# A change to a kernel

A Trainium2 kernel in Tile. Each change is traced through the code before it is run; then its result is given, and at the end why.

## The inputs

From the reference program:

~~~python
D_MODEL = 1024
BATCH = 1
SEQ = 128
DEPTH = 2
DEC_BATCH = 1
DEC_SEQ = 1024
PAST_LEN = 128
GRID_W = 64
EPS = 1e-6
D_CONV = 512
CONV_K = 31
NA_HEADS = 8
HEAD_DIM = 64
D_ATT = NA_HEADS * HEAD_DIM
NA_ROWS = 8
NA_COLS = 16
NA_QCB = 16
NA_KCB = NA_QCB + NA_COLS
ATT_SCALE = HEAD_DIM ** -0.5
Q_BLOCK = 128
D_IN_EVEN = 3 * D_CONV + 4 * D_ATT
SPLITS_EVEN = (D_CONV, 2 * D_CONV, 3 * D_CONV, 3 * D_CONV + D_ATT, 3 * D_CONV + 2 * D_ATT, 3 * D_CONV + 3 * D_ATT)
D_POOL = D_MODEL
POOL_WINDOWS = (2, 4, 8, 16)
POOL_GROUPS = 4
POOL_GD = D_POOL // POOL_GROUPS
kernel_name = 'hybrid_conv_natten_pool_diffusion_step'
_drawn_inputs = setup_inputs
def setup_inputs(seed: int = 0) -> dict:
    key = jax.random.key(seed)
    ks = jax.random.split(key, 32)
    def nrm(k, shape, s):
        return jax.random.normal(k, shape, jnp.float32) * s
    d = D_MODEL
    return {
        'x_prompt': nrm(ks[0], (BATCH, SEQ, d), 1.0),
        'x_sample': nrm(ks[1], (DEC_BATCH, DEC_SEQ, d), 1.0),
        'cache_k_0': nrm(ks[2], (DEC_BATCH, PAST_LEN, NA_HEADS, HEAD_DIM), 1.0),
        'cache_v_0': nrm(ks[3], (DEC_BATCH, PAST_LEN, NA_HEADS, HEAD_DIM), 1.0),
        'c': nrm(ks[4], (DEC_BATCH, d), 1.0),
        'c_ctx': nrm(ks[5], (d,), 1.0),
        'norm_g_0': 1.0 + nrm(ks[6], (d,), 0.02),
        'w_ada_0': nrm(ks[7], (d, 3 * d), 0.5 * d ** -0.5),
        'b_ada_0': nrm(ks[8], (3 * d,), 0.02),
        'w_in_0': nrm(ks[9], (d, D_IN_EVEN), d ** -0.5),
        'conv_w_0': nrm(ks[10], (CONV_K, D_CONV), CONV_K ** -0.5),
        'conv_b_0': nrm(ks[11], (D_CONV,), 0.01),
        'conv_ln_g_0': 1.0 + nrm(ks[12], (D_CONV,), 0.02),
        'conv_ln_b_0': nrm(ks[13], (D_CONV,), 0.01),
        'q_norm_0': 1.0 + nrm(ks[14], (HEAD_DIM,), 0.02),
        'k_norm_0': 1.0 + nrm(ks[15], (HEAD_DIM,), 0.02),
        'rpb_0': nrm(ks[16], (NA_HEADS, 2 * NA_ROWS - 1, 2 * NA_COLS - 1), 0.1),
        'w_out_0': nrm(ks[17], (D_CONV + D_ATT, d), (D_CONV + D_ATT) ** -0.5),
        'norm_g_1': 1.0 + nrm(ks[18], (d,), 0.02),
        'w_ada_1': nrm(ks[19], (d, 3 * d), 0.5 * d ** -0.5),
        'b_ada_1': nrm(ks[20], (3 * d,), 0.02),
        'w_in_1': nrm(ks[21], (d, 2 * D_POOL), d ** -0.5),
        'pool_w_1': nrm(ks[22], (POOL_GROUPS, POOL_GD, POOL_GD), POOL_GD ** -0.5),
        'pool_scale_1': 1.0 + nrm(ks[23], (D_POOL,), 0.02),
        'w_out_1': nrm(ks[24], (D_POOL, d), D_POOL ** -0.5),
    }
def setup_inputs(seed=0):
    import zlib
    import numpy as np
    out = dict(_drawn_inputs(seed))
    spreads = {}
    factors = {'cache_k_0': 7.048,
     'cache_v_0': 5.5,
     'norm_g_0': 2.836,
     'conv_b_0': 8.0,
     'conv_ln_g_0': 8.0,
     'conv_ln_b_0': 38.186,
     'q_norm_0': 8.0,
     'k_norm_0': 3.024,
     'rpb_0': 200.0,
     'norm_g_1': 8.0,
     'b_ada_1': 4.28,
     'pool_scale_1': 68.002}
    for name, (base, spread) in spreads.items():
        noise = np.random.default_rng([zlib.crc32(name.encode()), seed]).standard_normal(out[name].shape)
        drawn = base * np.exp(spread * noise) if base else spread * noise
        out[name] = jnp.asarray(drawn.astype(out[name].dtype))
    for name, factor in factors.items():
        out[name] = (out[name] * factor).astype(out[name].dtype)
    return out
~~~

## The kernel

This version passes the check below. Parts that the changes do not touch are left out, as marked.

~~~python
from collections import deque
from contextlib import ExitStack
import numpy as np
import concourse.bass as bass
import concourse.tile as tile
from concourse import mybir
from concourse.masks import make_identity
F32 = mybir.dt.float32
F32R = mybir.dt.float32r
AF = mybir.ActivationFunctionType
ALU = mybir.AluOpType
AX = mybir.AxisListType
P = 128
EPS = 1e-6
NEG = -1e30
D = 1024
G = 384
SLOT = 1536
WUNIT = 1024
V_C, V_CC, V_NG, V_BA, V_CB, V_LG, V_LB, V_PS, V_QN, V_KN = 0, 8, (16, 48), (24, 56), 80, 84, 88, 92, 100, 101
# ... lines 21 to 24 left out
def body(tc, A, O):
    nc = tc.nc
    with ExitStack() as ctx:
        const = ctx.enter_context(tc.tile_pool(name="const", bufs=1))
        wp = ctx.enter_context(tc.tile_pool(name="wp", bufs=2))
# ... lines 30 to 34 left out
def _body(tc, nc, A, O, const, wp, arena, tmpp, smp, psp):
    ve, se, gp, te, sy = nc.vector, nc.scalar, nc.gpsimd, nc.tensor, nc.sync
# ... lines 37 to 40 left out
    def slot(i, dtype=F32, name="s"):
        return arena.tile([P, SLOT], dtype, tag=f"S{i}", bufs=1, name=nm(name))
    def bank(tag):
        return psp.tile([P, 512], F32, tag=tag, bufs={"mm": 4, "tp": 2, "cv": 2}[tag], name=nm(tag))
# ... lines 45 to 54 left out
    def f(ap):
        return ap.bitcast(F32)
# ... lines 57 to 69 left out
    for r0, src, n in (
        (V_C, A["c"][0], 8), (V_CC, A["c_ctx"], 8), (V_NG[0], A["norm_g_0"], 8), (V_BA[0], A["b_ada_0"], 24),
    ):
        (se if r0 == V_CC else sy).dma_start(rows[r0 : r0 + n, :P], src.rearrange("(r p) -> r p", p=P))
    XS = (12, 13, 14, 15, 17, 19, 20, 12, 13)
    def x_src(t):
        return A["x_prompt"][0] if t == 8 else A["x_sample"][0, t * P : (t + 1) * P, :]
# ... lines 77 to 80 left out
    def rstd_of(ss, n, scale, width=1):
# ... lines 82 to 93 left out
        se.activation(slot(18, name="junk")[:, :D], xt[t], AF.Square, accum_out=ss)
# ... lines 95 to 100 left out
    V = const.tile([P, NV], F32, name="V")
# ... lines 102 to 109 left out
    ve.tensor_scalar(sc.rearrange("p k c -> p c k"), cu.rearrange("p (c k) -> p c k", c=2), 0.5, None, ALU.mult)
    vq = const.tile([P, 12], F32, name="vq")
    qn8, lgh, lbh = vq[:, 0:1], vq[:, 1:5], vq[:, 5:9]
    kn = V[:, V_KN : V_KN + 1]
# ... lines 114 to 116 left out
    late = [
        (rows2[r0 - NV0 : r0 - NV0 + n, :P], src.rearrange("(r p) -> r p", p=P))
        for r0, src, n in (
# ... lines 120 to 123 left out
    for r0, src in ((V_QN, A["q_norm_0"]), (V_KN, A["k_norm_0"])):
        late.append((
            rows2[r0 - NV0 : r0 - NV0 + 1, :P].rearrange("o (a d) -> o a d", a=2),
            src.unsqueeze(0).unsqueeze(0).broadcast_to([1, 2, 64]),
        ))
    late.append((knb, A["k_norm_0"].unsqueeze(0).broadcast_to([P, 64])))
    late.append((cwn[:31, :], A["conv_w_0"]))
    def late_vectors():
        ps = bank("tp")
        te.transpose(out=ps[:, : NV - NV0], in_=rows2[: NV - NV0, :P], identity=ident[: NV - NV0, : NV - NV0])
        ve.tensor_copy(V[:, NV0:], ps[:, : NV - NV0])
        ve.tensor_scalar(qn8, V[:, V_QN : V_QN + 1], 0.125, None, ALU.mult)
        ve.tensor_scalar(lgh, V[:, V_LG : V_LG + 4], 0.5, None, ALU.mult)
        ve.tensor_scalar(lbh, V[:, V_LB : V_LB + 4], 0.5, None, ALU.mult)
        ps = bank("tp")
        for c in range(4):
            te.transpose(out=ps[:, c * 32 : c * 32 + 31], in_=cwn[:31, c * P : (c + 1) * P], identity=ident[:31, :31])
        ve.tensor_scalar(convw[:, :, :31], ps[:, :P].rearrange("p (c k) -> p c k", c=4)[:, :, :31], 0.5, None, ALU.mult)
    def split(raw, n=WUNIT, c=256):
        hi = wp.tile([P, WUNIT], F32R, tag="whi", bufs=4, name=nm("whi"))
        lo = wp.tile([P, WUNIT], F32R, tag="wlo", bufs=4, name=nm("wlo"))
        se.copy(hi[:, :n], raw[:, :n])
        ve.tensor_tensor(lo[:, :n], raw[:, :n], f(hi[:, :n]), ALU.subtract)
        return hi.rearrange("p (k c) -> p k c", c=c), lo.rearrange("p (k c) -> p k c", c=c)
    W0_AT = {1: ((0, 0),), 2: ((0, 1), (1, 0)), 3: ((1, 1),)}
    def load_raw0(c, u):
        wi = A["w_in_0"]
        mem = slot((18, 20)[c], name="raw")[:, :WUNIT] if u else None
        return load_raw([wi[:, c * P : (c + 1) * P], wi[:, 512 + c * P : 512 + (c + 1) * P]], (4 * u,), mem)[0]
    def load_raw(srcs, at=None, mem=None):
        raws = []
        if srcs and srcs[0].shape[1] == 512:
            for k0 in range(0, srcs[0].shape[0] // P, 2):
                raw = wp.tile([P, WUNIT], F32, tag="raw", bufs=2, name=nm("raw"))
                sy.dma_start(raw.rearrange("p (k c) -> p k c", c=512), srcs[0][k0 * P : (k0 + 2) * P, :].rearrange("(k p) c -> p k c", p=P))
                raws.append((raw, WUNIT, 512))
            return raws
        nk = srcs[0].shape[0] // P if srcs else 0
        for k0 in at or range(0, nk, 4):
# ... lines 163 to 165 left out
            for s in srcs:
                w = s.shape[1]
                sy.dma_start(
# ... lines 169 to 172 left out
            raws.append((raw, n * 256))
# ... lines 174 to 188 left out
    def bg(ns):
        owed[0] += ns
        i = 0
        while owed[0] > 0 and i < len(streams):
            v = next(streams[i], 0)
# ... lines 194 to 200 left out
    def bg_until(cond):
        while streams and not cond():
            if next(streams[0], 0) == 0:
                del streams[0]
    def dma_later(dst, src):
        with tc.issue_after(last["x"]):
            last["d"] = sy.dma_start(dst, src)
    SH = [const.tile([P, 8, 2], F32, name=f"SH{l}") for l in range(2)]
    SC = [const.tile([P, 8, 2], F32, name=f"SC{l}") for l in range(2)]
    gsc = [tc.dram_tile([2, D], F32, name=f"gsc{l}") for l in range(2)]
    def fin_shift(l, dst, src, k0, n):
        b = V[:, V_BA[l] + k0 : V_BA[l] + k0 + n].unsqueeze(2).broadcast_to([P, n, 2])
        ve.tensor_tensor(dst[:, k0 : k0 + n, :], src, b, ALU.add)
    def fin_scale(l, dst, src, k0, n):
        b = V[:, V_BA[l] + 8 + k0 : V_BA[l] + 8 + k0 + n].unsqueeze(2).broadcast_to([P, n, 2])
        g = V[:, V_NG[l] + k0 : V_NG[l] + k0 + n].unsqueeze(2).broadcast_to([P, n, 2])
        ve.tensor_tensor(dst[:, k0 : k0 + n, :], src, b, ALU.add)
        ve.scalar_tensor_tensor(dst[:, k0 : k0 + n, :], dst[:, k0 : k0 + n, :], 1.0, g, ALU.add, ALU.mult)
    WAS = (0, 1, 2, 3, 4, 5, 6, 7, 8, 9, 10, 11, 16, 21, 22, 23)
    ads = [const.tile([P, P], F32, name=f"ads{i}") for i in range(2)]
    for t in ads:
        gp.memset(t, 0.0)
# ... lines 223 to 226 left out
    for m in range(4):
        for t in X_AT.get(m, ()):
            norm_x(t)
        for c, u in W0_AT.get(m, ()):
            first_w[c, u] = split(*load_raw0(c, u))
        for kh in range(2):
            for x in range(2):
                t = slot(WAS[4 * m + 2 * kh + x], name="wada")[:, :D].rearrange("p (k c) -> p k c", c=256)
                c0 = x * D + m * 256
                sy.dma_start(t, A["w_ada_0"][kh * 512 : (kh + 1) * 512, c0 : c0 + 256].rearrange("(k p) c -> p k c", p=P))
                wt[m, kh, x] = t
                if m and late:
                    sy.dma_start(*late.pop(0))
    def ada0(m):
        adp = bank("cv")
# ... lines 242 to 252 left out
        adt = bank("cv")
# ... lines 254 to 259 left out
    def ada_strips(l, col, n, fin):
        st = {}
        def step(k):
            w = slot(ADS[st_i[0] % len(ADS)], name="wad")[:, : 4 * n]
            st_i[0] += 1
            dma_later(w, A[f"w_ada_{l}"][k * P : (k + 1) * P, col : col + 4 * n])
            if k == 0:
                st["b"] = bank("tp")
            for q in range(4):
                r = 32 * q
                te.matmul(
                    st["b"][r : r + 2, :n], sc[:, k, :], w[:, q * n : (q + 1) * n],
                    start=(k == 0), stop=(k == 7), tile_position=(0, r),
                )
            if k == 7:
                fin(st["b"])
        for k in range(8):
            adq.append(lambda k=k: step(k))
    st_i = [0]
    def ada_steps(n=None):
        while adq and n != 0:
            adq.popleft()()
            n = None if n is None else n - 1
    def ada_cols(l, b, c0):
        t = tmp("adr")
        gp.memset(t[:98, :G], 0.0)
        for r in range(0, P, 32):
            ve.tensor_copy(t[r : r + 2, :G], b[r : r + 2, :G])
        o = bank("tp")
        for i in range(3):
            te.transpose(out=o[:, i * P : i * P + 98], in_=t[:98, i * P : (i + 1) * P], identity=ident[:98, :98])
        for q in range(4):
            i = 0
            while i < 3 and c0 + 3 * q + i < 16:
                c = c0 + 3 * q + i
                m = min(3 - i, 8 - c % 8)
                src = o[:, :G].rearrange("p (i x) -> p i x", i=3)[:, i : i + m, 32 * q : 32 * q + 2]
                if c < 8:
                    fin_shift(l, SH[l], src, c, m)
                else:
                    fin_scale(l, SC[l], src, c - 8, m)
                i += m
    def ada_gate(l, b, n, q0, a0):
        r, hb = tmp("gr"), tmp("gb")
        g0 = 0
        for q in range(q0, 4):
            a = a0 if q == q0 else 0
            p = slice(32 * q, 32 * q + 2)
            src = A[f"b_ada_{l}"][2 * D + g0 : 2 * D + g0 + n - a]
            sy.dma_start(hb[p, a:n], src.unsqueeze(0).broadcast_to([2, n - a]))
            ve.tensor_tensor(r[p, a:n], b[p, a:n], hb[p, a:n], ALU.add)
            ve.tensor_scalar(r[p, a:n], r[p, a:n], 0.5, None, ALU.mult)
            sy.dma_start(gsc[l][:, g0 : g0 + n - a], r[p, a:n])
            g0 += n - a
    def ada_rest():
# ... lines 315 to 317 left out
        ada_strips(0, 2 * D, 256, lambda b: ada_gate(0, b, 256, 0, 0))
        ada_strips(1, 0, G, lambda b: ada_cols(1, b, 0))
        ada_strips(1, 4 * G, G, fin11)
    def load_gates(l):
        gt = {}
        for c in range(2):
            for hf in range(2):
                gt[c, hf] = gtile(2 * c + hf)
                sy.dma_start(gt[c, hf], gsc[l][c : c + 1, hf * 512 : (hf + 1) * 512].broadcast_to([P, 512]))
        return gt
    def make_h(g, src, l, hs, then=None):
        for k in range(8):
            if then and k % 2 == 0:
                ada0(k // 2)
            b = bank("tp" if k % 2 == 0 or then else "cv")
            for i in range(3):
                te.transpose(out=b[:, i * P : (i + 1) * P], in_=src[i][:, k * P : (k + 1) * P], identity=ident)
            hi, lo = hsl(hs, 0, k, g), hsl(hs, 1, k, g)
            t = tmp("h")
            for a, e, c in ((0, G, 0),) if g < 2 else ((0, 256, 0), (256, G, 1)):
                s, o = SC[l][:, k, c : c + 1], SH[l][:, k, c : c + 1]
                se.activation(t[:, a:e], b[:, a:e], AF.Identity, bias=o, scale=s)
            ve.tensor_copy(hi, t[:, :G])
            (ve if k % 2 else gp).tensor_tensor(lo, t[:, :G], f(hi), ALU.subtract)
            if then:
                then(k)
    def hslots(ids):
        return [
            tuple(slot(i, F32R, "h").rearrange("p (k t) -> p k t", t=G) for i in ids[2 * kh : 2 * kh + 2]) for kh in range(2)
# ... lines 347 to 353 left out
    vs = tc.dram_tile([D, 512], F32, name="vscr")
    y0d = tc.dram_tile([9 * P, D], F32, name="y0scr")
# ... lines 356 to 359 left out
    zc, za, qkn = {}, {}, {}
    ut = {}
    def silu2(ps, out, n=G):
        th = tmp("th")
        se.activation(th[:, :n], ps, AF.Tanh, scale=0.5)
        ve.scalar_tensor_tensor(out, th[:, :n], 1.0, ps, ALU.add, ALU.mult)
    NPTS = (6, 14, 15, 15)
    ready, done, accs = {}, [], {}
    def pool_tap(c, g, k):
        u = ut[c]
        if g not in zc:
            zc[g] = slot(18 + g, name="zc").rearrange("p (k t) -> p k t", t=G)
        z = zc[g][:, c, :]
        w = convw[:, c, k : k + 1]
        pr = z if k == 0 else gr[:, 1200 + (k % 2) * 400 : 1200 + (k % 2) * 400 + G]
        for off, n, o in PIECES[g]:
            src = u[:, off + k : off + k + n]
            if k == 0:
                se.activation(pr[:, o : o + n], src, AF.Identity, bias=V[:, V_CB + c : V_CB + c + 1], scale=w)
            else:
                se.activation(pr[:, o : o + n], src, AF.Copy, scale=w)
        if k:
            gp.tensor_tensor(z, z, pr, ALU.add)
    def tap(c, g, k):
        u = ut[c]
        if k == NPTS[c]:
            accs[c, g] = bank("cv")
        z = zc[g][:, c, :]
        for off, n, o in PIECES[g]:
            src = u[:, off + k : off + k + n]
            acc = accs[c, g][:, o : o + n]
            zp = z[:, o : o + n]
            ve.scalar_tensor_tensor(
                zp if k == 30 else acc, src, convw[:, c, k : k + 1], zp if k == NPTS[c] else acc, ALU.mult, ALU.add
            )
    def conv_stream():
        seq = [(c, g) for c in range(4) for g in range(3)]
        ahead = 0
        for i, (c, g) in enumerate(seq):
            while ready.get(c, 0) < min(3, g + 2):
# ... lines 400 to 403 left out
            for k in range(NPTS[c], 31):
                tap(c, g, k)
                if i + 1 < len(seq) and ahead < NPTS[seq[i + 1][0]] and ready.get(seq[i + 1][0], 0) >= min(3, seq[i + 1][1] + 2):
# ... lines 407 to 409 left out
            if g == 2:
                done.append(c)
    normed = []
    def ln_stream():
        for g in range(3):
            for v in layer_norm(g):
                yield v
            normed.append(g)
    def layer_norm(g):
        st, bs = {}, []
        def stats_in(i):
            b = bank("tp")
            for c in range(4):
                te.transpose(out=b[:, c * P : (c + 1) * P], in_=zc[g][:, c, i * P : (i + 1) * P], identity=ident)
            bs.append(b)
        def stats(i):
            b = bs.pop(0)
# ... lines 427 to 431 left out
            ve.tensor_scalar(mr, mv[:, 0:1], r, -1.0, ALU.mult, ALU.mult)
            y = gtile(i)
            se.activation(y, b, AF.Identity, bias=mr, scale=r)
            st[i] = y
        def act_in(c):
            b = bank("tp")
            for i in range(3):
                te.transpose(out=b[:, i * P : (i + 1) * P], in_=st[i][:, c * P : (c + 1) * P], identity=ident)
            bs.append(b)
        def act(c):
            b = bs.pop(0)
            x2 = tmp("x2")
            se.activation(x2[:, :G], b[:, :G], AF.Identity, bias=lbh[:, c : c + 1], scale=lgh[:, c : c + 1])
            th = tmp("th")
            se.activation(th[:, :G], x2[:, :G], AF.Tanh)
            ve.scalar_tensor_tensor(zc[g][:, c, :], th[:, :G], 1.0, x2[:, :G], ALU.add, ALU.mult)
# ... lines 448 to 461 left out
    def p_ab(c):
        def glu(c, g, pa_, pb_):
            if g == 0:
                ut[c] = slot(US[c], name="u")[:, :UW] if c < 3 else gr[:, :UW]
                gp.memset(ut[c][:, 0:15], 0.0)
                gp.memset(ut[c][:, 1039:1054], 0.0)
                gp.memset(ut[c][:, 1182:1197], 0.0)
            th = tmp("th")
            se.activation(th[:, :G], pb_[:, :G], AF.Tanh, scale=0.5)
            for a, n, d in ((0, G, 15 + g * G),) if g < 2 else ((0, 256, 15 + 768), (256, P, 1054)):
                ve.scalar_tensor_tensor(ut[c][:, d : d + n], th[:, a : a + n], 1.0, pa_[:, a : a + n], ALU.add, ALU.mult)
            ready[c] = g + 1
        def fn(W):
            for g in range(3):
                if c == 0 and g == 0:
                    bs = [(units[x], bank("mm"), bank("mm")) for x in range(2)]
# ... lines 478 to 486 left out
                elif c != 1 or g:
                    pa_, pb_ = bank("mm"), bank("mm")
# ... lines 489 to 497 left out
    def p_v(vb):
        def fn(W):
            for t in range(0, 9, 2):
                b = bank("mm")
# ... lines 502 to 504 left out
                if t == 8:
                    se.copy(VP[:, vb * 256 : (vb + 1) * 256], b[:, :256])
                else:
                    s = tmp("vst")
                    se.copy(s, b)
                    se.dma_start(
# ... lines 511 to 515 left out
            if vb == 1:
                se.dma_start(O[3][0], VP.rearrange("p (h d) -> p h d", d=64))
# ... lines 518 to 520 left out
    def p_qk(pr):
        def fn(W):
# ... lines 523 to 526 left out
            for t in range(0, 9, 2):
                n = min(2, 9 - t)
                b = bank("mm")
# ... lines 530 to 532 left out
                se.activation(sq[:, : n * 256], b[:, : n * 256], AF.Square)
                ss = small(4 * n, "ssq")
                ve.tensor_reduce(ss, sq[:, : n * 256].rearrange("p (h d) -> p h d", d=64), AX.X, ALU.add)
                r = rstd_of(ss, 64, 1.0 / 64, 4 * n)
                for i in range(n):
                    tt = t + i
                    if (tt // 3, pr // 2) not in qkn:
                        qkn[tt // 3, pr // 2] = slot(12 + (tt // 3) * 2 + pr // 2, name="qk").rearrange("p (t c) -> p t c", c=512)
                    ve.tensor_tensor(
# ... lines 542 to 544 left out
                        ALU.mult,
                    )
                if t == 8:
                    s = tmp("kst")
                    gp.tensor_tensor(
# ... lines 550 to 552 left out
                        ALU.mult,
                    )
                    gp.dma_start(O[2][0, :, 2 * pr : 2 * pr + 2, :], s[:, :P].rearrange("p (h d) -> p h d", d=64))
                bg(3200)
        return fn
    def p_gb(blk):
        def fn(W):
            if blk == 0:
                bg_until(lambda: len(done) >= 3)
                streams.append(ln_stream())
            for s in range(2):
                for g in range(3):
                    if g not in za:
                        za[g] = slot(21 + g, name="za").rearrange("p (k t) -> p k t", t=G)
                    b = bank("mm")
                    chain_ws(b[:, :G], W, s * P, h0, g)
                    silu2(b[:, :G], za[g][:, 2 * blk + s, :])
                    bg(1500)
        return fn
    def p_ga(W0, W1):
        for g in range(3):
            for i in range(4):
                b = bank("mm")
                chain_ws(b[:, :G], (W0, W1)[i // 2], (i % 2) * P, h0, g)
                bg(1500)
                bg_until(lambda: len(normed) > g)
                t2 = tmp("t2")
# ... lines 580 to 589 stand in the diff
        t = slot(16, name="neg")
        gp.memset(t[:, :1440], NEG)
        dma_later(TB.rearrange("a b c d e -> (a b) (c d e)"), t[:, :1440])
        rp = A["rpb_0"]
        cs = 3 * 8 * 15 * 32
        def fill(jt, cq, n, w0, dw, i0, di):
            dst = bass.AP(TB.tensor, TB.offset + cq * cs + jt * 3840 + w0, [[32, 120], [cs + dw, n], [1, 16]])
            src = bass.AP(rp.tensor, rp.offset + i0, [[31, 120], [di, n], [1, 16]])
            sy.dma_start(dst, src)
        fill(0, 0, 8, 0, 0, 15, -1)
        fill(0, 8, 8, 0, 1, 7, 0)
        fill(1, 0, 16, 0, 1, 7, 0)
        fill(2, 0, 8, 8, 1, 7, 0)
        fill(2, 8, 8, 16, 0, 7, -1)
    EX = tc.dram_tile([8, 16, 3, 8, 256], F32, name="texp")
    def bias_windows():
        for m in range(8):
            sy.dma_start(
                EX[m].rearrange("q j h k -> (q j h) k"),
                TB[:, :, :, 7 - m : 15 - m, :].rearrange("q j h r w -> (q j h) (r w)"),
            )
    hold = {}
# ... lines 612 to 616 left out
    def bias_init(hf):
        for e in range(2):
            bias[hf, e] = slot(BS[hf][e], name="bias").rearrange("p (j k) -> p j k", k=512)
            win = bias[hf, e][:, :, 128:512] if hf == 0 else bias[hf, e][:, :, 0:384]
            cx = bias[hf, e][:, :, 0:128] if hf == 0 else bias[hf, e][:, :, 384:512]
            (gp if hf else ve).memset(win, NEG)
            (gp if hf else ve).memset(cx, 0.0)
    def bias_load(pr, hf):
        runs = ((0, 5), (5, 6), (6, 7), (7, 8)) if hf == 0 else ((0, 1), (1, 2), (2, 3), (3, 4), (4, 8))
        for e in range(2):
            h = 2 * pr + e
            for a, b in runs:
                off = 128 + RS[0][a] * 32 if hf == 0 else (RS[1][a] - 4) * 32
                m = 7 - DR0[hf][a]
                sy.dma_start(
# ... lines 632 to 644 left out
                dma_later(d[:, : 32 - rot, :], s[:, rot:, :])
                dma_later(d[:, 32 - rot :, :], s[:, :rot, :])
    def v_windows():
        for j in range(4):
            sy.dma_start(
                vwd[j, 0:4].rearrange("x (r w) c -> (x r) (w c)", r=4),
                vs.rearrange("(g w) c -> g w c", w=64)[:, CB[j] : CB[j] + 32, :].rearrange("g w c -> g (w c)"),
            )
    def v_load(pr):
        vw = {}
        for jj in range(2):
            x = VS[pr % 2][jj]
            t = (slot(x, name="vw") if x is not None else gr_tile())[:, :1280].rearrange("p (x c) -> p x c", c=P)
            sy.dma_start(t, vwd[2 * jj : 2 * jj + 2, :, :, pr * P : (pr + 1) * P].rearrange("j x m c -> m (j x) c"))
            for j in range(2):
                vw[2 * jj + j] = [t[:, 5 * j + x, :] for x in range(5)]
        return vw
    qkT = {}
    H = (slice(0, 64), slice(64, 128))
    def prep(pr):
        st = {}
# ... lines 666 to 698 stand in the diff
            se.copy(hv, cx)
# ... lines 700 to 709 stand in the diff
            g = a // G
            m = min(n, (g + 1) * G - a)
            out.append((za[g][:, c, a - g * G : a - g * G + m], m))
            a, n = a + m, n - m
        return out
    def scores(step):
        pr, hf, j0 = step
        qh, ql, kh, kl, _ = qkT[pr]
        o = 0 if hf == 0 else 512
        ps, sts = [], []
        def matmuls(i):
            j = j0 + i
            bs = [bank("mm"), bank("mm")]
            qo = slice(hf * 512 + j * P, hf * 512 + (j + 1) * P)
            for n, (q, k) in enumerate(((qh, kh), (qh, kl), (ql, kh))):
                for e in range(2):
                    kv = k[H[e], o : o + 1024].rearrange("p (r c) -> p r c", c=64)[:, :, CB[j] : CB[j] + 32]
                    te.matmul(bs[e].rearrange("p (r c) -> p r c", c=32), q[H[e], qo], kv, start=(n == 0), stop=(n == 2))
            ps.append(wp.tile([P, 2, 512], F32, tag="whi", bufs=4, name=nm("p")))
            sts.append(small(8, "st"))
            for e in range(2):
                ve.tensor_tensor_reduce(
                    out=ps[i][:, e, :], in0=bs[e], in1=bias[hf, e][:, JT[j], :], scale=-1.0, scalar=3e38, op0=ALU.add, op1=ALU.min,
                    accum_out=sts[i][:, e : e + 1],
                )
        def exp(i, e):
            p, st = ps[i][:, e, :], sts[i]
            se.activation(p, p, AF.Exp, bias=st[:, e : e + 1], scale=-1.0, accum_out=st[:, 2 + e : 3 + e])
        def norm(i):
            st = sts[i]
            ve.reciprocal(st[:, 4:6], st[:, 2:4])
            for e in range(2):
                gp.tensor_scalar(ps[i][:, e, :], ps[i][:, e, :], st[:, 4 + e : 5 + e], 0.0, ALU.mult, ALU.add)
        return matmuls, exp, norm, ps
    def turn(tb, p):
        for x in range(4):
            te.transpose(out=tb[:, x * P : (x + 1) * P], in_=p[:, x * P : (x + 1) * P], identity=ident)
    def values(step, pts, vw):
        pr, hf, j0 = step
        ob = bank("cv")
        order = (4, 0, 1, 2) if hf == 0 else (1, 2, 3, 4)
        for i in range(2):
            for n, x in enumerate(order):
                for e in range(2):
                    te.matmul(
                        ob[64 * e : 64 * e + 64, i * P : (i + 1) * P], vw[j0 + i][x][:, 64 * e : 64 * e + 64],
                        pts[i][:, e, n * P : (n + 1) * P], start=(n == 0), stop=(n == 3),
                    )
        def gate():
            r = 0
            for zp, m in za_tok(pr, hf * 512, 512):
                nr = m // 64
                zv = zp.rearrange("p (r c) -> p r c", c=64)[:, :, 16 * j0 : 16 * j0 + 32].rearrange("p r (j c) -> p r j c", j=2)
                ov = ob[:, : 2 * P].rearrange("p (j r c) -> p r j c", j=2, c=16)[:, r : r + nr, :, :]
                ve.tensor_tensor(zv, ov, zv, ALU.mult)
                r += nr
        return gate
    def prompt_attention(pr):
# ... lines 768 to 774 stand in the diff
            for e in range(2):
                ve.tensor_reduce(st[:, e : e + 1], bs[e][:, :P], AX.X, ALU.max)
# ... lines 777 to 801 stand in the diff
            bias_init(0)
# ... lines 803 to 809 stand in the diff
                hold["V"] = v_load(0)
    def first_scores():
        mm, ex, norm, ps = hold["S"] = scores(STEPS[0])
        for i in range(2):
            mm(i)
# ... lines 815 to 829 stand in the diff
        E = mybir.EngineType
        with tc.manual_schedule(engines={E.PE, E.Activation, E.DVE}):
            attention_steps()
# ... lines 833 to 863 stand in the diff
                gate()
            if s == n - 1:
# ... lines 866 to 900 stand in the diff
        hi = [slot(i, F32R, "wrh").rearrange("p (k c) -> p k c", c=512) for i in ids[:3]]
        lo = [slot(i, F32R, "wrl").rearrange("p (k c) -> p k c", c=512) for i in ids[3:]]
        rvs = []
        def load(k0):
            raw = wp.tile([P, WUNIT], F32, tag="raw", bufs=2, name=nm("raw"))
            rvs.append(raw.rearrange("p (k c) -> p k c", c=512))
            sy.dma_start(rvs[-1], A[f"w_out_{l}"][k0 * P : (k0 + 2) * P, 512:1024].rearrange("(k p) c -> p k c", p=P))
        for k0 in range(0, 2 * ahead, 2):
            load(k0)
        yield hi, lo
        for k0 in range(0, 8, 2):
            rv = rvs[k0 // 2]
            for k in (k0, k0 + 1):
                if k % 2 and l:
                    se.copy(hi[k // 3][:, k % 3, :], rv[:, k - k0, :])
                else:
                    gp.tensor_scalar(hi[k // 3][:, k % 3, :], rv[:, k - k0, :], 1.0, 0.0, ALU.mult, ALU.add)
                ve.tensor_tensor(lo[k // 3][:, k % 3, :], rv[:, k - k0, :], f(hi[k // 3][:, k % 3, :]), ALU.subtract)
            if k0 + 2 * ahead < 8:
                load(k0 + 2 * ahead)
            yield hi, lo
    def zsplit(zt, t, ids):
# ... lines 923 to 932 stand in the diff
            for i, (p, q) in enumerate(((0, 0), (0, 1), (1, 0))):
                te.matmul(b[:, c0 : c0 + n], zs[p][:, k, :], WL[k // 2][q][:, k % 2, c0 : c0 + n], start=(k == 0 and i == 0), stop=(k == 7 and i == 2))
        return b
    def out_right(zs, WR):
        b = bank("mm")
        for k in range(8):
            for i, (p, q) in enumerate(((0, 0), (0, 1), (1, 0))):
                te.matmul(b, zs[p][:, k, :], WR[q][k // 3][:, k % 3, :], start=(k == 0 and i == 0), stop=(k == 7 and i == 2))
        return b
    def add_gated(y, b, hf, gate):
        t = tmp("og")
        ve.tensor_tensor(t, b, gate, ALU.mult)
        yv = y[:, hf * 512 : (hf + 1) * 512]
# ... lines 946 to 968 stand in the diff
            s2 = small(2, "ss2")
            for hf in range(2):
                j = tmp("junk")
                se.activation(j, y[:, hf * 512 : (hf + 1) * 512], AF.Square, accum_out=s2[:, hf : hf + 1])
            ss = small(1, "ss")
            ve.tensor_tensor(ss, s2[:, 0:1], s2[:, 1:2], ALU.add)
            r = rstd_of(ss, D, 1.0 / D)
            ve.tensor_scalar(y, y, r, None, ALU.mult)
            xn.append(y)
            if t % 3 == 2:
                g = t // 3
                h1[g] = hslots(H1S[g])
                make_h(g, xn, 1, h1)
                xn = []
    def out1(WL, WR, gate, z1):
        pend = None
        for t in range(9):
            y = slot((17, 16, 0, 1)[t % 4], name="y")[:, :D]
            sy.dma_start(y, y0d[t * P : (t + 1) * P, :])
            zs = zsplit(z1, t, ((19, 22), (13, 15))[t % 2])
            c = 1 if t == 8 else 0
            if t < 8:
                add_gated(y, out_left(zs, WL), 0, gate[c, 0])
                add_gated(y, out_right(zs, WR), 1, gate[c, 1])
                gp.dma_start(O[1][0, t * P : (t + 1) * P, :], y)
            else:
                for a, n in ((512, 512), (0, 256), (256, 256)):
                    b = out_right(zs, WR) if a == 512 else out_left(zs, WL, a, n)
                    o = tmp("og")
                    yv = y[:, a : a + n]
                    ve.tensor_tensor(o[:, :n], b[:, a % 512 : a % 512 + n], gate[c, a // 512][:, a % 512 : a % 512 + n], ALU.mult)
                    ve.tensor_tensor(yv, yv, o[:, :n], ALU.add)
                    sy.dma_start(O[0][0, :, a : a + n], yv)
    Z1S = ((20, 4), (23, 5), (8, 9))
    UPS = (0, 1)
    DS = ((2, 3), (6, 7))
# ... lines 1005 to 1007 left out
    def p_u(gi_):
        def fn(W):
            w = 2 << gi_
            for s in range(2):
                u = slot(UPS[s], name="up")[:, :PUW]
                gp.memset(u[:, 0:PU0], 0.0)
                gp.memset(u[:, PU0 + 1024 : PU1], 0.0)
                gp.memset(u[:, PU1 + P : PUW], 0.0)
                for g in range(3):
                    b = bank("mm")
                    chain_ws(b[:, :G], W, s * P, h1, g)
                    if g < 2:
                        se.copy(u[:, PU0 + g * G : PU0 + (g + 1) * G], b[:, :G])
                    else:
                        se.copy(u[:, PU0 + 768 : PU0 + 1024], b[:, :256])
                        se.copy(u[:, PU1 : PU1 + P], b[:, 256:G])
                    bg(2500)
                hi, lo = (slot(i, F32R, "d")[:, : 3 * G] for i in DS[s])
                dd[s] = (hi, lo)
                streams.append(pool_stream(u, hi, lo, w))
        return fn
    def pool_stream(u, hi, lo, w):
        for seg in SEG:
            pool_seg(u, seg, hi, lo, w)
            yield 1000.0 + 500 * w.bit_length()
    def pool_seg(u, seg, hi, lo, w):
        g, x0, n, o, first, last = seg
        src, s0 = u, 0
        m = 1
        while m < w:
# ... lines 1038 to 1044 left out
            ve.tensor_tensor(t[:, :k], src[:, s0 + a0 : s0 + a0 + k], src[:, s0 + b0 : s0 + b0 + k], ALU.add)
            src, s0 = t, -lo_
            m *= 2
        sv = src[:, s0 + x0 : s0 + x0 + n]
        if first:
            e = sv[:, : w // 2]
            ve.tensor_tensor(e, e, corr[w][:, : w // 2], ALU.mult)
        if last and w > 2:
            e = sv[:, n - (w // 2 - 1) :]
            ve.tensor_tensor(e, e, corr[w][:, w // 2 : w - 1], ALU.mult)
        ve.scalar_tensor_tensor(sv, sv, 1.0 / w, u[:, x0 : x0 + n], ALU.mult, ALU.subtract)
        c0 = g * G + o
        se.copy(hi[:, c0 : c0 + n], sv)
        ve.tensor_tensor(lo[:, c0 : c0 + n], sv, f(hi[:, c0 : c0 + n]), ALU.subtract)
    def p_g(gi_):
        def fn(W):
            for s in range(2):
                k = 2 * gi_ + s
                for g in range(3):
                    if (g, k // 4) not in z1:
                        z1[g, k // 4] = slot(Z1S[g][k // 4], name="z1").rearrange("p (k t) -> p k t", t=G)
                    b = bank("mm")
# ... lines 1067 to 1070 left out
    def p_pool(gi_):
        def fn(W):
            bg_until(lambda: False)
            for s in range(2):
                k = 2 * gi_ + s
                for g in range(3):
                    b = bank("mm")
# ... lines 1078 to 1084 left out
                    zv = z1[g, k // 4][:, k % 4, :]
                    ve.scalar_tensor_tensor(zv, b[:, :G], V[:, V_PS + k : V_PS + k + 1], zv, ALU.mult, ALU.mult)
# ... lines 1087 to 1089 left out
    for c in range(4):
        items.append(([wi0[:, c * P : (c + 1) * P], wi0[:, 512 + c * P : 512 + (c + 1) * P]], p_ab(c)))
    for vb in range(2):
        items.append(([wi0[:, 2560 + vb * 256 : 2560 + (vb + 1) * 256]], p_v(vb)))
    for pr in range(4):
        items.append(([wi0[:, 1536 + pr * P : 1536 + (pr + 1) * P], wi0[:, 2048 + pr * P : 2048 + (pr + 1) * P]], p_qk(pr)))
    for blk in range(2):
        items.append(([wi0[:, 3072 + blk * 256 : 3072 + (blk + 1) * 256]], p_gb(blk)))
    def keep(key, then=None):
        def fn(W):
            hold[key] = W
# ... lines 1101 to 1103 left out
    items.append(([wi0[:, 1024:1280]], keep("GA")))
    items.append(([wi0[:, 1280:1536]], lambda W: p_ga(hold["GA"], W)))
    L0_AT = len(items) + 1
    items.append(([], lambda W: attention()))
    items.append(([A["w_out_0"][0:512, 0:512]], keep("L0")))
    def go_out0():
        out0(hold["L0"] + hold["L1"], hold["R"], hold["gate"])
    items.append(([A["w_out_0"][512:1024, 0:512]], keep("L1", go_out0)))
    for gi_ in range(4):
        items.append(([wi1[:, gi_ * 256 : (gi_ + 1) * 256]], p_u(gi_)))
        items.append(([wi1[:, 1024 + gi_ * 256 : 1024 + (gi_ + 1) * 256]], p_g(gi_)))
        items.append(([A["pool_w_1"][gi_]], p_pool(gi_)))
    items.append(([A["w_out_1"][0:512, 0:512]], keep("L0")))
    def go_out1():
        *_, WR = load_right(1, (10, 11, 12, 14, 18, 21))
        gate = load_gates(1)
        out1(hold["L0"] + hold["L1"], WR, gate, z1)
    items.append(([A["w_out_1"][512:1024, 0:512]], keep("L1", go_out1)))
    ada_rest()
    streams.append(conv_stream())
# ... lines 1124 to 1132 left out
    for i in range(len(items)):
        a, b = ahead.get(i, (1, 2))
# ... lines 1135 to 1147 left out
def kernel(**inputs):
# ... lines 1149 to 1157 left out
    for i, shape in enumerate(_OUTS):
        a_out.append(nc.dram_tensor(f"out_{i}", shape, mybir.dt.float32, kind="ExternalOutput").ap())
# ... lines 1160 to 1163 left out
~~~

## The check

Each version is built for the chip and then run in the instruction-level simulator with its race detector on. The run must end, and the outputs must be finite and agree with the reference within bounds. A version can fail by a data race, a semaphore race, a deadlock, NaN or inf, wrong values, a read of memory that it has not written, or a refusal by the build. The simulator fills memory that was never written with NaN and refuses most reads of bytes that still belong to an earlier tile. Tile gives a tile its slot at its first write; tiles of one tag take their slots in the order in which the code first writes them, while other ready work may be reordered; a deadlock over slots is found when the kernel is built.

## Change 1, to the kernel above

~~~diff
--- before.py
+++ after.py
@@ -580,10 +580,8 @@
                 silu2(b[:, :G], t2[:, :G])
                 z = zc[g][:, i, :]
                 ve.tensor_tensor(z, z, t2[:, :G], ALU.mult)
-                if g == 2 and i == 1:
+                if g == 2 and i == 2:
                     first_scores()
-                if g == 2 and i == 2:
-                    first_turned()
             attention_ahead(g)
     TB = tc.dram_tile([16, 3, 8, 15, 32], F32, name="tbias")
     def bias_table():
@@ -666,33 +664,31 @@
         def two_parts(b, hi, lo, sc_):
             se.activation(hi, b, AF.Copy, scale=sc_)
             return lambda: ve.scalar_tensor_tensor(lo, b, sc_, f(hi), ALU.mult, ALU.subtract)
-        def q_half(i):
+        def q_half(i, tag):
             if i == 0:
                 st["q"] = [slot(x, F32R, "q")[:, :D] for x in QS[pr % 2]]
-            b = bank("cv")
+            b = bank(tag)
             for t in range(4):
                 o = b.rearrange("p (j r c) -> p r j c", j=4, c=16)[:, 2 * t : 2 * t + 2, :, :]
                 te.transpose(out=o, in_=qk_at(4 * i + t, pr)[:, 0:P], identity=ident)
             o = slice(i * 512, (i + 1) * 512)
             return two_parts(b, st["q"][0][:, o], st["q"][1][:, o], qn8)
-        def k_half(i):
-            b = bank("cv")
+        def k_half(i, tag):
+            b = bank(tag)
             for t in range(4):
                 te.transpose(out=b[:, t * P : (t + 1) * P], in_=qk_at(4 * i + t, pr)[:, P : 2 * P], identity=ident)
             if i == 0:
                 st["k"] = [slot(x, F32R, "k") for x in KS[pr % 2]]
             o = slice(256 + i * 512, 768 + i * 512)
             return two_parts(b, st["k"][0][:, o], st["k"][1][:, o], kn)
-        def rest():
+        def rest(tag):
             qc = tmp("qc")
             ck = qc[:, 2 * P : 3 * P]
             last["ck"] = sy.dma_start(ck, A["cache_k_0"][0].rearrange("m h d -> m (h d)")[:, pr * P : (pr + 1) * P]).ins
-            b = bank("cv")
+            b = bank(tag)
             te.transpose(out=b[:, 0:P], in_=qk_at(8, pr)[:, 0:P], identity=ident)
             te.transpose(out=b[:, P : 2 * P], in_=qk_at(8, pr)[:, P : 2 * P], identity=ident)
             te.transpose(out=b[:, 2 * P : 3 * P], in_=ck, identity=ident)
-            se.activation(qc[:, 0:P], b[:, 0:P], AF.Copy, scale=qn8)
-            se.activation(qc[:, P : 2 * P], b[:, P : 2 * P], AF.Copy, scale=kn)
             cx = b[:, 2 * P : 3 * P].rearrange("p (r w) -> p r w", w=32).unsqueeze(2).broadcast_to([P, 4, 2, 32])
             kh, kl = st["k"]
             hv, lv = (x[:, 0:256].rearrange("p (r a w) -> p r a w", a=2, w=32) for x in (kh, kl))
@@ -700,10 +696,12 @@
             qkT[pr] = (*st["q"], kh, kl, qc[:, : 2 * P])
             def later():
                 ve.tensor_tensor(lv, cx, f(hv), ALU.subtract)
+                ve.tensor_scalar(qc[:, 0:P], b[:, 0:P], qn8, None, ALU.mult)
+                ve.tensor_scalar(qc[:, P : 2 * P], b[:, P : 2 * P], kn, None, ALU.mult)
                 for x in (kh, kl):
                     gp.tensor_scalar(x[:, 1280:1536], f(x[:, 0:256]), 1.0, 0.0, ALU.mult, ALU.add)
             return later
-        return [lambda: q_half(0), lambda: q_half(1), lambda: k_half(0), lambda: k_half(1), rest]
+        return [lambda x: q_half(0, x), lambda x: q_half(1, x), lambda x: k_half(0, x), lambda x: k_half(1, x), rest]
     def za_tok(c, a, n):
         out = []
         while n > 0:
@@ -768,7 +766,7 @@
         qp = qkT[pr][4]
         pp = tmp("pp")
         st = small(8, "st")
-        def first():
+        def first(tag):
             bs = [bank("cv"), bank("tp")]
             for e in range(2):
                 te.matmul(bs[e][:, :P], qp[64 * e : 64 * e + 64, :P], qp[64 * e : 64 * e + 64, P : 2 * P], start=True, stop=True)
@@ -777,25 +775,26 @@
             ve.tensor_scalar(st[:, 2:4], st[:, 0:2], -1.0, None, ALU.mult)
             for e in range(2):
                 se.activation(pp[:, e * P : (e + 1) * P], bs[e][:, :P], AF.Exp, bias=st[:, 2 + e : 3 + e], accum_out=st[:, 4 + e : 5 + e])
-        def second():
-            ve.reciprocal(st[:, 6:8], st[:, 4:6])
-            for e in range(2):
-                gp.tensor_scalar(pp[:, e * P : (e + 1) * P], pp[:, e * P : (e + 1) * P], st[:, 6 + e : 7 + e], 0.0, ALU.mult, ALU.add)
-        def third():
-            tb = bank("tp")
+            def later():
+                ve.reciprocal(st[:, 6:8], st[:, 4:6])
+                for e in range(2):
+                    gp.tensor_scalar(pp[:, e * P : (e + 1) * P], pp[:, e * P : (e + 1) * P], st[:, 6 + e : 7 + e], 0.0, ALU.mult, ALU.add)
+            return later
+        def second(tag):
+            tb = bank(tag)
             for e in range(2):
                 te.transpose(out=tb[:, e * P : (e + 1) * P], in_=pp[:, e * P : (e + 1) * P], identity=ident)
-            se.copy(pp[:, 2 * P : 4 * P], tb[:, : 2 * P])
-        def fourth():
-            ob = bank("cv")
+            return lambda: ve.tensor_copy(pp[:, 2 * P : 4 * P], tb[:, : 2 * P])
+        def third(tag):
+            ob = bank(tag)
             for e in range(2):
                 te.matmul(
                     ob[64 * e : 64 * e + 64, :P], VP[:, pr * P + 64 * e : pr * P + 64 * e + 64], pp[:, (2 + e) * P : (3 + e) * P],
                     start=True, stop=True,
                 )
             zv = za[2][:, pr, 256:384]
-            ve.tensor_tensor(zv, ob[:, :P], zv, ALU.mult)
-        return first, second, third, fourth
+            return lambda: ve.tensor_tensor(zv, ob[:, :P], zv, ALU.mult)
+        return first, second, third
     STEPS = [(pr, hf, j0) for pr in range(4) for hf in range(2) for j0 in (0, 2)]
     def attention_ahead(g):
         if g == 0:
@@ -803,7 +802,7 @@
             bias_load(0, 0)
         elif g == 1:
             for piece in prep(0):
-                piece()()
+                piece("cv")()
             bias_init(1)
             bias_load(0, 1)
             with tc.issue_after(last["ck"]):
@@ -815,15 +814,6 @@
             for e in range(2):
                 ex(i, e)
             norm(i)
-    def first_turned():
-        pt = hold["T"] = new_pt()
-        for x in range(4):
-            tb = bank(("tp", "cv")[x % 2])
-            turn(tb, hold["S"][3][x // 2][:, x % 2, :])
-            if x % 2:
-                ve.tensor_copy(pt[x // 2][:, x % 2, :], tb)
-            else:
-                se.copy(pt[x // 2][:, x % 2, :], tb)
     def new_pt():
         return [wp.tile([P, 2, 512], F32, tag="wlo", bufs=4, name=nm("pt")) for _ in range(2)]
     def attention():
@@ -833,31 +823,40 @@
     def attention_steps():
         nonlocal gr
         n = len(STEPS)
-        sc_, vw, pts = {0: hold["S"]}, {0: hold["V"]}, {0: hold["T"]}
-        pieces, later, right = [], [], None
+        sc_, vw, pts = {0: hold["S"]}, {0: hold["V"]}, {}
+        right = load_right(0, (13, 15, 17, 2, 3, 4))
         for s in range(n + 1):
             i, pr = s % 4, s // 4
-            while later:
-                later.pop(0)()
+            last_ = pr == 3
             nxt = None
             if s + 1 < n:
                 nxt = sc_[s + 1] = scores(STEPS[s + 1])
                 nxt[0](0)
                 nxt[0](1)
-                nxt[1](0, 0)
-                nxt[1](0, 1)
-                nxt[1](1, 0)
                 if pr < 3 and i in (0, 2):
                     bias_load(pr + 1, i // 2)
             if i == 0 and pr < 4:
                 pieces = prep(pr + 1) if pr < 3 else []
                 prompt = prompt_attention(pr)
-            if s >= n - 1:
-                out0_zs(s - n + 1)
+                ab = ([*prompt, None], [None] * 4) if last_ else ((pieces[0], pieces[2], pieces[4], prompt[1]), (pieces[1], pieces[3], prompt[0], prompt[2]))
+            if s == n - 2:
+                zs_part(0, 0)
+            if s == n - 1:
+                zs_part(0, 1)
+                zs_part(1, 0)
+                zs_part(1, 1)
             if s == n:
                 out0_ahead(1)
                 units[L0_AT] = [split(*r) for r in raws[L0_AT]]
+            if nxt:
+                nxt[1](0, 0)
+            a = ab[0][i]("cv") if s < n and ab[0][i] else None
             gate = values(STEPS[s - 1], pts.pop(s - 1), vw[STEPS[s - 1][0]]) if s else None
+            if nxt:
+                nxt[1](0, 1)
+                nxt[1](1, 0)
+            if a:
+                a()
             if nxt:
                 nxt[2](0)
             if gate:
@@ -866,35 +865,33 @@
                 out0_ahead(0)
             if s == n:
                 break
-            if s:
-                ps = sc_.pop(s)[3]
-                pt = pts[s] = new_pt()
-                tbs = [bank("tp"), bank("tp"), bank("cv")]
-                for x in range(3):
-                    turn(tbs[x], ps[x // 2][:, x % 2, :])
-                for x in range(2):
-                    se.copy(pt[0][:, x, :], tbs[x])
+            ps = sc_.pop(s)[3]
+            pt = pts[s] = new_pt()
+            tbs = [bank("tp"), bank("tp"), bank("cv")]
+            for x in range(3):
+                turn(tbs[x], ps[x // 2][:, x % 2, :])
+            for x in range(2):
+                se.copy(pt[0][:, x, :], tbs[x])
             if nxt:
                 nxt[1](1, 1)
-            if s:
-                tb = bank("tp")
-                turn(tb, ps[1][:, 1, :])
-                se.copy(pt[1][:, 0, :], tbs[2])
-                ve.tensor_copy(pt[1][:, 1, :], tb)
+            b = ab[1][i]("tp") if ab[1][i] else None
+            tb = bank("tp")
+            turn(tb, ps[1][:, 1, :])
+            se.copy(pt[1][:, 0, :], tbs[2])
+            ve.tensor_copy(pt[1][:, 1, :], tb)
             if nxt:
                 nxt[2](1)
-            prompt[i]()
-            for piece in pieces[2 * i : 2 * i + 2]:
-                later.append(piece())
+            if b:
+                b()
             if i == 2 and pr < 3:
                 vw[pr + 1] = v_load(pr + 1)
-            if s == n - 6:
-                right = load_right(0, (13, 15, 17, 2, 3, 4))
-            if s == n - 4:
+            if s >= n - 5 and s < n:
+                hold["R"] = next(right)
+            if s == n - 3:
                 gr = gr_tile()
                 hold["gate"] = load_gates(0)
-            if n - 6 <= s < n - 1:
-                hold["R"] = next(right)
+                y_of(0)
+                y_of(1)
             if s == n - 2:
                 raws[L0_AT] = load_raw(items[L0_AT][0])
     def load_right(l, ids, ahead=2):
@@ -923,10 +920,12 @@
         g, a = t // 3, (t % 3) * P
         hi, lo = (slot(i, F32R, "zs")[:, :D].rearrange("p (k t) -> p k t", t=P) for i in ids)
         for kh in range(2):
-            src = zt[g, kh][:, :, a : a + P]
-            se.copy(hi[:, 4 * kh : 4 * kh + 4, :], src)
-            ve.tensor_tensor(lo[:, 4 * kh : 4 * kh + 4, :], src, f(hi[:, 4 * kh : 4 * kh + 4, :]), ALU.subtract)
+            zpart((hi, lo), zt[g, kh][:, :, a : a + P], kh)
         return hi, lo
+    def zpart(zs, src, kh):
+        hi, lo = (z[:, 4 * kh : 4 * kh + 4, :] for z in zs)
+        se.copy(hi, src)
+        ve.tensor_tensor(lo, src, f(hi), ALU.subtract)
     def out_left(zs, WL, c0=0, n=512):
         b = bank("mm")
         for k in range(8):
@@ -946,23 +945,27 @@
         gp.tensor_tensor(yv, yv, t, ALU.add)
     h1 = {}
     H1S = ((10, 11, 12, 14), (18, 21, 19, 22), (13, 15, 17, 16))
+    first_out, zs0, y0 = {}, {}, {}
     def y_of(t):
-        y = slot((0, 1, 8, 16)[t % 4], name="y")[:, :D]
-        sy.dma_start(y, x_src(t))
-        return y
-    first_out, zs0 = {}, {}
-    def out0_zs(t):
-        zs0[t] = zsplit({(g, kh): (zc, za)[kh][g] for g in range(3) for kh in range(2)}, t, ((5, 6), (7, 9))[t % 2])
+        y0[t] = slot((0, 1, 6, 16)[t % 4], name="y")[:, :D]
+        sy.dma_start(y0[t], x_src(t))
+    def zs_part(t, kh):
+        g, a = t // 3, (t % 3) * P
+        if t not in zs0:
+            zs0[t] = [slot(i, F32R, "zs")[:, :D].rearrange("p (k t) -> p k t", t=P) for i in ((5, 8), (7, 9))[t % 2]]
+        zpart(zs0[t], (zc, za)[kh][g][:, :, a : a + P], kh)
     def out0_ahead(t):
-        first_out[t] = (y_of(t), out_right(zs0[t], hold["R"]))
+        first_out[t] = out_right(zs0[t], hold["R"])
     def out0(WL, WR, gate):
         xn = []
         for t in range(9):
             c = 1 if t == 8 else 0
             if t not in first_out:
-                out0_zs(t)
-            zs = zs0[t]
-            y, b = first_out.get(t) or (y_of(t), out_right(zs, WR))
+                zs_part(t, 0)
+                zs_part(t, 1)
+                y_of(t)
+            zs, y = zs0[t], y0[t]
+            b = first_out.get(t) or out_right(zs, WR)
             add_gated(y, b, 1, gate[c, 1])
             add_gated(y, out_left(zs, WL), 0, gate[c, 0])
             gp.dma_start(y0d[t * P : (t + 1) * P, :], y)
~~~

### Trace

1. The diff, hunk by hunk.
 (a) `p_ga`: `first_scores()` moves to g=2, i=2, and `first_turned` is gone.
 (b) `prep`: the pieces take a bank tag. The `qc` scalings move from ScalarE to VectorE inside `later`.
 (c) `prompt_attention`: four parts become three, each returning a closing VectorE call.
 (d) `attention_ahead`: `piece("cv")()`.
 (e) `attention_steps`: new interleaving on tags "cv" and "tp". `right` is created up front, `zs_part` is called at s=n-2 and n-1, and `hold["T"]` is dropped.
 (f) Tail of the step: turns now run for s=0 too, `next(right)` runs at s from n-5 to n-1, and `y_of(0)`, `y_of(1)` run at s=n-3.
 (g) `zsplit` is factored into `zpart`.
 (h) `out0`: slots 6 and 8 swap between `y` and `zs`, and `zs_part`, `y0` and `first_out` are split.

2. (a) and the missing `first_turned`. Does step 0 still produce `pts[0]`? `pts` starts as `{}`. At s=0, `ps = sc_.pop(s)[3]` takes the tiles from `hold["S"]`, and `pt = pts[s] = new_pt()` is filled by four turns. At s=1, `values(STEPS[0], pts.pop(0), ...)` reads them. `first_scores` runs both matmuls, all exponentials and both norms, so the probabilities exist before the turn. Closed by `pts[s] = new_pt()`.

3. (b) The scalar moves. `ve.tensor_scalar(qc[:, 0:P], b[:, 0:P], qn8, None, ALU.mult)` has one PSUM tensor input, a [P,1] SBUF scalar and an SBUF output. The Trainium skill's PSUM page lets VectorE read PSUM with at most one tensor input from it; pointer scalars do not count. Legal. The `qc` columns 0:2P are written in `later`, run by `a()` at i=2. Their reader for pair pr+1 is `first`, later in code. Ordered.

4. (c) and (e), banks at a middle step with pr<3, i=2 (s=6). `a` is `rest("cv")`, which takes one "cv" bank. `values` takes the second. `a()` and `gate()` release both before `tbs` takes one "cv" and two "tp". The two `se.copy(pt[0]...)` calls free the "tp" banks. Then `b = first("tp")` opens one "cv" (freed by `gate`) and one "tp" (`tbs[0]`), and `tb` takes the other "tp". No allocation waits on an instruction later in the order.

5. i=3 (s=7): `a = second("cv")` transposes `pp` after `first`'s `later` ran at s=6. `a()` copies to `pp[:, 2P:4P]`, and `third("tp")` reads that as moving operand after `a()`. At s=12 to 14 the list is `[*prompt, None]`, four entries, so the index i stays in range. At s=16 the guard `s < n` skips `a`, and the break comes before `ab[1]` is used. Closed.

6. Life of `qc`. `rest` for pr+1 now first writes its `qc` in the `a` place of i=2, while `first` for pr reads the old `qc` in the `b` place of the same step. Formerly `prompt[0]()` read it at i=0. Two `qc` tiles therefore overlap. The buffer count of `tmp` lies among the lines left out, so this cannot be decided here.

7. (f) The right-hand weights. n = 16. `load_right` is a generator. The first `next` creates the slot tiles, starts two raw loads and yields with no weight written. The following four run `for k0 in range(0, 8, 2)`, each writing `hi[k // 3][:, k % 3, :]` and `lo[k // 3]` for k0 and k0+1. So five `next` calls are needed: setup, then k=0,1, then k=2,3, then k=4,5, then k=6,7.

8. Before the change, `if n - 6 <= s < n - 1` gave s=10, 11, 12, 13, 14. All five were done before step 15. Now `if s >= n - 5 and s < n` gives s=11 (setup), 12 (k=0,1), 13 (k=2,3), 14 (k=4,5), 15 (k=6,7). The call stands in the tail of the step, after the turns.

9. Who reads them first? The kernel prints `if s == n - 1:` right after `gate()`, and the next line is the hunk's context line `out0_ahead(0)`. This is at s=15, before `if s == n: break`, before the turns, and so before that step's `next(right)`. `out0_ahead(0)` calls `out_right(zs0[0], hold["R"])`, whose loop is `for k in range(8)` with `WR[q][k // 3][:, k % 3, :]`.

10. By hand at that call:
 - k=0 to 2 read `hi[0]` and `lo[0]`, written at s=12 and 13.
 - k=3 to 5 read `hi[1]` and `lo[1]`, written at s=13 and 14.
 - k=6 and 7 read `hi[2]` (slot 17) and `lo[2]` (slot 4).

 The only writes into those two tiles come at k=6 and 7, in the fifth `next`, later in the same step. Could an earlier write fill them? k // 3 = 2 occurs only for k=6 and 7, so the two tiles have had no write at all under these names. Could the dependency tracking put the write first? The read precedes the write in code, so the later write is ordered after the read, not before it. PE's order is fixed there as well by `manual_schedule`.

11. The remaining places. `zs_part(0,0)` at s=14 and the rest at s=15 fill `zs0[0]` before `out0_ahead(0)`, and `zs0[1]` is full before `out0_ahead(1)` at s=16, when the fifth `next` has also run. `y_of(0)` and `y_of(1)` precede their use in `out0`. For t≥2, `out0` calls both `zs_part` halves and `y_of(t)`. The early owners of slots 0, 1, 5, 6 and 8 are in left-out lines.

12. Weighing. Step 10 is certain on every schedule: the first output product multiplies by weight tiles for k=6 and 7 that nobody has written yet, whose bytes are either the previous owner's or none. The `qc` overlap of step 6 is only a possibility. The forecast is a read of memory not written under that tile's name, met no later than s=15; a builder's objection to the unwritten tile is the lesser alternative.

Verdict before the run: it reads memory that it has not written, or goes out of bounds (chance of passing: 3 in 100).

### Result

The version read memory that it had not written, or went out of bounds.

~~~text
RuntimeError: Attempt to read data for sbuf tensor wrh_815_6186 (id: 544) accessed memory that's potentially conflicting with
  - qk_363_3584 (line 42, 
~~~

## Trying a fix

Step 10 found it: `wrh_815_6186` fits `hi[2]` in slot 17, still holding `qk_363_3584` (12 + 2*2 + 1 = 17); the message is cut after `line 42`. The window `s >= n - 5` is at fault; starting it one step earlier supplies all weights before `out0_ahead(0)`.

~~~diff
--- before.py
+++ after.py
@@ -886,5 +886,5 @@
             if i == 2 and pr < 3:
                 vw[pr + 1] = v_load(pr + 1)
-            if s >= n - 5 and s < n:
+            if n - 6 <= s < n - 1:
                 hold["R"] = next(right)
             if s == n - 3:
~~~

The five `next(right)` calls fall at s=10 to 14, so `hi[2]` and `lo[2]` are written before `out0_ahead(0)` at s=15. The last `qk_at` reads, in `rest` for pair 3, come earlier in s=10, and the first weight write at s=11. The failing version built, so the new bank order has no slot deadlock. Earlier writes to slots 2, 3, 4 match the passing kernel's steps; a fault hidden in later steps is the remaining risk. Chance of passing: 85 in 100.

The patched version passed the check.

The four `next` calls that write weights now stand at s = 11 to 14, before `out0_ahead(0)`, and the pass bears this out. Which tiles hold slots 2, 3 and 4 during the attention is not printed, so the try's sentence on those slots rests on the pass. It cures the fault in the check; the patched version was not run on a chip. The line goes back to the window of s = 10 to 14, so the one-step delay is given up; the rest of the change stands. Moving the fifth `next(right)` from the tail of s = 15 to just before `out0_ahead(0)` would keep the delay for the other calls, untested.

## Why change 1 failed

A tile gets its slot at its first write, and a read that stands before that write in the code is not made to wait for it; the check states the first half, and the code's order gives the second. Change 1 left the fifth `next(right)`, the only one that writes `hi[2]` and `lo[2]`, after `out0_ahead(0)` at s = 15; before the change the window `n - 6 <= s < n - 1` ended at s = 14. On a chip the unrepaired order would likewise multiply by stale bytes (not run there).

The trace in hindsight. Steps 7 to 10 decided it and hold. Step 1 (c) is wrong in a detail that does not bear on it: the `later` that `first` returns makes one VectorE call, `ve.reciprocal`, and closes with two `gp.tensor_scalar` calls. The `qc` overlap of step 6 rested on the left-out buffer count of `tmp`; the patched version keeps those lines unchanged and passed, so that doubt closes for the check. Step 11 overlooks that the first owners of its slots, the `wada` tiles placed by `WAS`, are printed; later owners may stand in lines left out, and they stand in the patched version too.

To carry over. When a change moves writes to other places in a loop, such as a generator's `next` calls, count the calls that the writes need and check that each call stands, in the code's order, before the first read of what it writes.
